# A change to a kernel

A Trainium2 kernel in raw Bass. Each change is traced through the code before it is run; then its result is given, and at the end why.

## The inputs

From the reference program:

~~~python
D_MODEL = 1024
BATCH = 1
SEQ = 256
DEPTH = 2
F32 = jnp.float32
EPS = 1e-6
MEM_LEN = 256
MAX_POS_OFFSET = 1024
SSM_WIDTH = 512
SSM_GROUP = 16
SSM_GROUPS = SSM_WIDTH // SSM_GROUP
SSM_STATE = 64
DT_MIN = 1e-3
DT_MAX = 1e-1
ATT_HEAD_DIM = 64
ATT_SLOTS = 4
DIL_PAIRS = ((128, 1), (512, 4), (2048, 16))
N_DIL = len(DIL_PAIRS)
ATT_HEADS = ATT_SLOTS * N_DIL
ATT_WIDTH = ATT_HEADS * ATT_HEAD_DIM
ATT_OUT = ATT_SLOTS * ATT_HEAD_DIM
BLOCK = 128
ROPE_THETA = 10000.0
X_HEADS = 4
X_HEAD_DIM = 128
X_WIDTH = X_HEADS * X_HEAD_DIM
N_BRANCH = 3
IN_COLS = SSM_WIDTH + 3 * ATT_WIDTH + X_WIDTH + N_BRANCH * D_MODEL
D_FF = 2816
N_EXPERTS = 8
TOP_K = 2
D_FF_EXPERT = 3584
N_DENSE = (DEPTH + 1) // 2
N_MOE = DEPTH // 2
kernel_name = 'hybrid_s5_dilated_memory_moe_block'
~~~

The reference program's inputs, by name, type and shape:

~~~text
x: float32 [1, 256, 1024]
mem: float32 [1, 256, 1024]
positions: int32 [1, 256]
norm_mix: float32 [2, 1024]
w_in: float32 [2, 1024, 6400]
ssm_a_re: float32 [2, 32, 64]
ssm_a_im: float32 [2, 32, 64]
ssm_log_dt: float32 [2, 32]
ssm_b_re: float32 [2, 32, 64, 16]
ssm_b_im: float32 [2, 32, 64, 16]
ssm_c_re: float32 [2, 32, 16, 64]
ssm_c_im: float32 [2, 32, 16, 64]
ssm_d: float32 [2, 512]
ssm_w_glu: float32 [2, 512, 1024]
w_ssm_out: float32 [2, 512, 1024]
att_q_norm: float32 [2, 64]
att_k_norm: float32 [2, 64]
w_att_out: float32 [2, 256, 1024]
norm_mem: float32 [2, 1024]
w_mem_kv: float32 [2, 1024, 1024]
mem_q_norm: float32 [2, 128]
mem_k_norm: float32 [2, 128]
w_mem_out: float32 [2, 512, 1024]
w_o: float32 [2, 1024, 1024]
norm_ffn: float32 [2, 1024]
ffn_w_gate: float32 [1, 1024, 2816]
ffn_w_up: float32 [1, 1024, 2816]
ffn_w_down: float32 [1, 2816, 1024]
moe_w_router: float32 [1, 1024, 8]
moe_w_gate: float32 [1, 8, 1024, 3584]
moe_w_up: float32 [1, 8, 1024, 3584]
moe_w_down: float32 [1, 8, 3584, 1024]
~~~

## The kernel

This version passes the check below. Parts that the changes do not touch are left out, as marked.

~~~python
import math
from contextlib import ExitStack
import numpy as np
import concourse.bass as bass
from concourse import mybir
F32 = mybir.dt.float32
F32R = mybir.dt.float32r
I32 = mybir.dt.int32
ALU = mybir.AluOpType
ACT = mybir.ActivationFunctionType
AX = mybir.AxisListType
P = 128
BANK = 512
NEG = -1e30
EPS = 1e-6
# ... lines 16 to 21 left out
def decoder_trunk(nc, x_in, mem_in, positions, norm_mix, w_in, a_re, a_im, log_dt, b_re, b_im,
# ... lines 23 to 25 left out
    _, SEQ, D = x_in.shape
    MEM = mem_in.shape[1]
    L = norm_mix.shape[0]
    C = SEQ // P
    KD = D // P
    COLS = w_in.shape[2]
    GROUPS, STATE = a_re.shape[1:]
    GCH = b_re.shape[3]
    SSM = GROUPS * GCH
    KS = SSM // P
    NJ = GROUPS * STATE // P
    HD = g_q.shape[1]
    SLOTS = w_att_out.shape[1] // HD
    DIL = (1, 4, 16)
    SPAN = 128
    NG = len(DIL)
    HEADS = NG * SLOTS
    AW = HEADS * HD
    XD = g_mq.shape[1]
    XW = w_mem_kv.shape[2] // 2
    XH = XW // XD
    Q0, K0, V0, MQ0, GATE0 = SSM, SSM + AW, SSM + 2 * AW, SSM + 3 * AW, SSM + 3 * AW + XW
# ... lines 48 to 51 left out
    TILE = 2048
    KT = TILE // BANK
    R = 3
    RM = 6
    H = 3
    KV_TILES, IN_FULL = 4, COLS // BANK
    MIX_TILES = KV_TILES + 2 * IN_FULL + 1 + 2 + 2 + 1 + 2 + 4
# ... lines 59 to 66 left out
    def sem(name):
        if name not in sems:
            sems[name] = ctx.enter_context(nc.semaphore(name))
        return sems[name]
    def buffers(stack):
        return lambda name, shape, dt=F32: stack.enter_context(nc.sbuf_tensor(name, shape, dt))
    with ctx:
# ... lines 74 to 81 left out
        hT = sb("hT", [P, KD, SEQ])
        xT_hi = sb("xT_hi", [P, KD, SEQ], F32R)
        ring_lo = renamed("ring_lo", [P, R, TILE], F32R)
        aT_last = renamed("aT_last", [P, 2, BANK], F32R)
        last_hi, last_lo = aT_last[:, 0], aT_last[:, 1]
        ring = sb("ring", [P, R, TILE])
        ident = sb("ident", [P, P])
        ones = sb("ones", [P, P])
        before = sb("before", [P, P])
        ramp_i = sb("ramp_i", [P, SEQ], I32)
        ramp = sb("ramp", [P, SEQ])
        NPAR = 3 * L * KD + L * KS + 2 * L
# ... lines 94 to 97 left out
        gmq = par[:, NPAR - 2 * L:NPAR].rearrange("p (g l) -> p l g", g=2)
# ... lines 99 to 109 left out
        mb = buffers(mix)
        hi_m = mb("hi_m", [P, 2, TILE], F32R)
        z = mb("z", [P, C, COLS])
        kv = mb("kv", [P, C, 2 * XW])
# ... lines 114 to 116 left out
        gT = mb("gT", [P, KS, SEQ])
        last_ring = ExitStack()
        ring_e = buffers(last_ring)("ring_e", [P, RM, TILE])
        last_ring.close()
        gT_hi = renamed("gT_hi", [P, KS, SEQ], F32R)
        bT = mb("bT", [P, NJ // 4, 2, P])
        gT_lo = renamed("gT_lo", [P, KS, SEQ], F32R)
        cT = mb("cT", [P, NJ, 2, 2 * GCH])
        pos_i = mb("pos_i", [P, C], I32)
        pos = mb("pos", [P, C])
        rgain = mb("rgain", [P, 2, 2, C, HD])
        spT = mb("spT", [P, 8, NJ])
        dt16 = mb("dt16", [NJ, 2])
        rqk = mb("rqk", [P, C, 2 * HEADS])
# ... lines 131 to 136 stand in the diff
        costab = eb("costab", [P, NJ, SEQ])
        sintab = eb("sintab", [P, NJ, SEQ])
        early.close()
        first = ExitStack()
        sb1 = buffers(first)
        invf = sb1("invf", [P, HD // 2])
        dist_i = sb1("dist_i", [P, C, SEQ], I32)
        grid_i = sb1("grid_i", [P, 2, SEQ], I32)
        ang = sb1("ang", [P, C, HD // 2])
        turns = sb1("turns", [P, C, HD // 2])
        first.close()
# ... lines 148 to 155 stand in the diff
        pr = lb("pr", [P, 2, NG * 2 * P])
        pT = lb("pT", [P, NG * 2 * P])
        qmT = lb("qmT", [P, XH, SEQ])
        kmT = lb("kmT", [P, XH, MEM])
        late.close()
        mix.close()
        ffn = ExitStack()
        fb = buffers(ffn)
        hi = fb("hi", [P, H, TILE], F32R)
# ... lines 165 to 190 left out
        def flat(t):
            names = "abcd"[:len(t.shape) - 1]
            return t[:].rearrange(f"p {' '.join(names)} -> p ({' '.join(names)})")
        def spread(a, axis, n):
            a = a.unsqueeze(axis)
            shape = list(a.shape)
            shape[axis] = n
            return a.to_broadcast(shape)
# ... lines 199 to 203 left out
        xT = (xT_hi, xT_lo)
# ... lines 205 to 237 left out
        full = [sem(f"tile_arrived_{r}") for r in range(R)]
        COL_TILES = 2 + IN_FULL + 1 + 2 + 1 + 3 * 2 + 2
        def tile_uses():
# ... lines 241 to 248 left out
                    col += 2 if kind == "two columns" else 1
                    if kind != "transposes":
                        uses.append(("columns_done", col))
            assert col == COL_TILES and len(uses) == MIX_TILES
# ... lines 253 to 259 stand in the diff
        ATT_UNITS = C * SLOTS
        UNITS = ATT_UNITS + C * XH // 2
# ... lines 262 to 268 stand in the diff
        FILL += [("glu", 0), ("glu", 1), (IN_FULL - 1, 0), (IN_FULL - 1, 1), (IN_FULL, 0)]
        AHEAD = len(FILL)
        FILL += [("transposes", 0), ("none", 0)]
        GLU_TILE, LAST_IN, OUT_TILE = 2 * (IN_FULL - 1), 2 * IN_FULL, 2 * IN_FULL + 3
        VALUE_COL = 2 + (IN_FULL - 1) + 2
        SOUT_COL = VALUE_COL + 3
        assert MIX_TILES == KV_TILES + OUT_TILE + 9
        assert (SSM_COLS + 1) * BANK >= GATE0 and len(FILL) == UNITS + 2
        BATCHES = (("ssm", 1), ("h", KD // 2), ("b", 2), ("c", 2), ("u", KS // 2), ("qk", HEADS // 2), ("mem_qk", XH),
                   ("att_out", 1), ("mem_out", XH // 2), ("merged", KD // 2), ("ffn", KD // 2))
# ... lines 279 to 306 left out
        def _(sp):
            def load(n, src, shift=0):
                if n >= R:
                    i = n - R if n < BASE[1] + R else n - R - BASE[1]
                    if MIX_TILES <= i and n < BASE[1] + R:
                        sp.wait_ge(sem("lo_ready"), i - MIX_TILES + 1 + R * shift)
                    else:
                        name, count = USES[i]
                        sp.wait_ge(sem(name), count + (0 if n < BASE[1] + R else {"columns_done": COL_TILES}.get(name, MIDDLE)))
                v = ring[:, n % R, :].rearrange("p (k n) -> p k n", n=src.shape[2])
                sp.dma_start(v, src).then_inc(full[n % R], 16)
# ... lines 318 to 332 left out
            for l in range(L):
                sp.dma_start(gqk[:, l, 0, :], g_q[l:l + 1, :].to_broadcast([P, HD])).then_inc(params, 16)
                sp.dma_start(gqk[:, l, 1, :], g_k[l:l + 1, :].to_broadcast([P, HD])).then_inc(params, 16)
# ... lines 336 to 358 left out
            def load_e(c, src, turn, first=False):
# ... lines 360 to 362 left out
                sp.dma_start(v, src).then_inc(full_e[c % RM], 16)
            def moe_src(e, f, i):
                w = (moe_gate, moe_gate, moe_up, moe_up)[i]
                src = w[0].rearrange("e k n -> (e k) n")[
                    bass.ds(e * D + (i % 2) * KT * P, KT * P), bass.ds(f * BANK, BANK)]
                return src.rearrange("(k p) n -> p k n", p=P)
            def moe_down_src(e, f, i):
                src = moe_down[0].rearrange("e k n -> (e k) n")[
# ... lines 371 to 402 left out
        def _(pool):
            built = sem("pool_chain")
            n = [0]
            def chain(ins):
                n[0] += 1
                ins.then_inc(built, 1)
                pool.wait_ge(built, n[0])
# ... lines 410 to 418 left out
            for i in range(HD // 2):
                nc.gpsimd.memset(invf[:, i:i + 1], float(np.float32(10000.0) ** np.float32(-i / (HD // 2))))
            for c in range(C):
                last = nc.gpsimd.iota(dist_i[:, c, :], pattern=[[-1, SEQ]], base=SEQ + c * P, channel_multiplier=1)
            last.then_inc(sem("consts_ready"), 1)
            for c in range(C):
# ... lines 425 to 433 stand in the diff
                rsqrt_mean(rs[:, 2:2 + C], ss[:, 2:2 + C], D, (sem("x_squared"), 2 * l + 1), sem("x_rs"))
                if l > 0:
                    load_matrices(nc.gpsimd, l)
                if l == 0:
                    pool.wait_ge(sem("grid_ready"), 1)
                    for c in range(C):
                        for g in range(NG):
                            last = nc.gpsimd.affine_select(out=gmask(c, g), in_=gmask(c, g), compare_op=ALU.is_ge, fill=NEG,
# ... lines 442 to 448 stand in the diff
            tr = [0]
            used = [0]
            def batch(ins, wait=None):
                if wait:
                    pe.wait_ge(*wait)
                if tr[0] >= 4:
                    pe.wait_ge(sem("transposed_used"), tr[0] - 3)
                col = 0
                for a in ins:
                    o = ps[0:a.shape[1], 4 + tr[0] % 4, col:col + a.shape[0]]
                    last = nc.tensor.transpose(o, a, ident[0:a.shape[0], 0:a.shape[0]])
                    col += a.shape[0]
                tr[0] += 1
                last.then_inc(sem("transposed"), 1)
            def tile(n, width=BANK):
                pe.wait_ge(full[n % R], 16 * (n // R + 1))
                return ring[:, n % R, :].rearrange("p (k n) -> p k n", n=width)
# ... lines 466 to 468 left out
                return nc.tensor.matmul(o, x_lo, w_hi, start=False, stop=end, skip_group_check=True)
            acc = [0]
            split_tiles = [0]
            def split_weights(n, width=BANK):
# ... lines 473 to 479 stand in the diff
                if acc[0] >= 2 and i == 0:
                    pe.wait_ge(sem("columns_used"), acc[0] - 1)
                split = len(lhs) == 2
                if split:
                    w_hi, w_lo = split_weights(n + i, width)
                else:
                    w = tile(n + i, width)
                for c in range(C):
                    for k in range(k_tile):
                        kk = i * k_tile + k
                        o, t = ps[:, pair + c, 0:width], slice(c * P, (c + 1) * P)
                        first, end = kk == 0, kk == tiles * k_tile - 1
                        if split:
                            last = split_product(o, lhs[0][:, kk, t], lhs[1][:, kk, t], w_hi[:, k, :], w_lo[:, k, :],
                                                 first, end)
                        else:
                            last = nc.tensor.matmul(o, lhs[0][:, kk, t], w[:, k, :], start=first, stop=end,
                                                    skip_group_check=True)
                    if c == 0 and between is not None:
                        between()
                if i < tiles - 1:
                    last.then_inc(sem("middle_tiles_used"), 1)
                else:
                    acc[0] += 1
                    last.then_inc(sem("columns_done"), 1)
# ... lines 505 to 507 left out
            def out_half_part(n, i, half, between=None):
                if i == 0:
                    pe.wait_ge(sem("columns_used"), acc[0] + half - 1)
# ... lines 511 to 520 left out
            def block_pairs(src, k0, k1, wait):
                for k in range(k0, k1, 2):
                    batch([src[:, c, (k + i) * P:(k + i + 1) * P] for i in range(2) for c in range(C)], wait)
            def mixer(l):
# ... lines 525 to 536 left out
                def coefficients():
                    batch([sp16[:, i, :] for i in (6, 7, 10, 11, 2, 3)], (sem("ssm_params"), l + 1))
# ... lines 539 to 548 left out
                n_in = n
# ... lines 550 to 555 left out
                pe.wait_ge(sem("columns_used"), acc[0])
# ... lines 557 to 570 left out
                def state_output(v):
# ... lines 572 to 574 left out
                    for i in range(2):
                        j = 2 * v + i
                        o = 32 * (j % 4)
                        for r in range(2):
                            last = nc.tensor.matmul(ps[o:o + 32, 6 + j // 4 % 2, 0:SEQ],
                                                    cT[:, j, r, :], wv[v % 2][:, i, r, :], start=r == 0, stop=r == 1,
                                                    skip_group_check=True)
                    last.then_inc(sem("y_done"), 1)
                rotated_input(0)
                for v in range(NJ // 2):
                    if v + 1 < NJ // 2:
                        rotated_input(v + 1)
# ... lines 587 to 602 stand in the diff
                        c, hd = (u - ATT_UNITS) // 2, (u - ATT_UNITS) % 2 * 2
                        for i in range(2):
                            last = nc.tensor.matmul(ps[:, 4, i * MEM:(i + 1) * MEM], qmT[:, hd + i, c * P:(c + 1) * P],
                                                    kmT[:, hd + i, :], start=True, stop=True)
                        return last
                    c, s = u // SLOTS, u % SLOTS
                    nk = (c + 1) * P
                    for g in range(NG):
                        hd = g * SLOTS + s
                        o = HD * (hd % 2)
                        bank, col = 4 + g * nk // BANK, g * nk % BANK
                        last = nc.tensor.matmul(ps[:, bank, col:col + nk], qkT[o:o + HD, 0, hd // 2, c * P:(c + 1) * P],
                                                qkT[o:o + HD, 1, hd // 2, 0:nk], start=True, stop=True)
# ... lines 616 to 622 left out
                def weigh_values(u):
                    nb = blocks_of(u)
                    for b in range(nb):
                        if u >= ATT_UNITS:
                            hd, kc = (u - ATT_UNITS) % 2 * 2 + b // 2, b % 2
# ... lines 628 to 638 left out
                for s in range(UNITS + 2):
# ... lines 640 to 652 left out
                    if s < len(FILL):
# ... lines 654 to 658 left out
                        elif t == "transposes":
                            pe.wait_ge(sem("glu_done"), l + 1)
                            pe.wait_ge(sem("columns_used"), acc[0] - 1)
# ... lines 662 to 678 left out
                pe.wait_ge(sem("columns_used"), acc[0])
# ... lines 680 to 685 left out
                for half in range(2):
                    pair = 2 * (acc[0] % 2)
                    pe.wait_ge(sem("columns_used"), acc[0] - 1)
# ... lines 689 to 698 left out
                part(n + 4, 0, 1, omT, KS, between=lambda: block_pairs(merged, 0, KT, (sem("merged_ready"), 2 * l + 1)))
# ... lines 700 to 702 left out
                block_pairs(merged, KT, KD, (sem("merged_ready"), 2 * l + 2))
# ... lines 704 to 706 left out
                out_half_part(n, 1, 1, between=lambda: block_pairs(x, 0, KT, (sem("x_half_ready"), l + 1)))
# ... lines 708 to 712 left out
            def dense():
# ... lines 714 to 759 left out
                block_pairs(x, KT, KD, (sem("x_mixed"), 1))
# ... lines 761 to 769 left out
            def experts():
                block_pairs(x, KT, KD, (sem("x_mixed"), 2))
# ... lines 772 to 786 left out
                def gather(count):
                    pe.wait_ge(sem("dispatch_ready"), count)
# ... lines 789 to 882 left out
        def _(act):
            emptied = [0]
            cols = [0]
            def from_batch(moves):
                act.wait_ge(sem("transposed"), emptied[0] + 1)
                for dst, src, scale in moves(ps[:, 4 + emptied[0] % 4, :]):
                    last = nc.scalar.activation(dst, src, ACT.Copy, scale=scale)
                emptied[0] += 1
                last.then_inc(sem("transposed_used"), 1)
            def pairs(dst, q, gain=None):
                def moves(b):
                    if gain is None:
                        return [(dst[:, q:q + 2, :], b.rearrange("p (k t) -> p k t", k=2), 1.0)]
                    return [(dst[:, q + i, :], b[:, i * SEQ:(i + 1) * SEQ], gain(q + i)) for i in range(2)]
                return moves
            split_tiles = [0]
            def weights_high(l, count=1):
                for _ in range(count):
                    m = split_tiles[0]
                    split_tiles[0] += 1
                    i = SPLIT[m - l * len(SPLIT)]
                    n = BASE[l] + i
# ... lines 905 to 911 stand in the diff
                pair = 2 * (cols[0] % 2)
                for c in range(C):
                    last = nc.scalar.activation(dst[:, c, :], ps[:, pair + c, 0:dst.shape[2]], ACT.Copy,
                                                scale=rs[:, 2 + c:3 + c])
                cols[0] += 1
                last.then_inc(sem("columns_used"), 1)
            def sum_squares(slot, src, done, junk=h):
                for c in range(C):
                    last = nc.scalar.activation(junk[:, c, 0:D], src[:, c, :], ACT.Square,
                                                accum_out=ss[:, slot + c:slot + c + 1])
                last.then_inc(sem(done), 1)
            def mixer(l):
# ... lines 924 to 926 left out
                if l == 0:
                    act.wait_ge(sem("par_transposed"), 1)
                    nc.scalar.activation(par[:], ps[:, 0, 0:NPAR], ACT.Copy).then_inc(sem("par_ready"), 1)
                    act.wait_ge(sem("par_ready"), 1)
                    for q in range(0, KD, 2):
# ... lines 932 to 935 left out
                        for i in range(2):
                            last = nc.scalar.activation(xT_hi[:, q + i, :], b[:, i * SEQ:(i + 1) * SEQ], ACT.Copy,
                                                        scale=gains[:, 1, 0, q + i:q + i + 1])
# ... lines 939 to 960 left out
                if l == 0:
                    act.wait_ge(sem("rope_angle_ready"), 1)
                    nc.scalar.activation(rope[:, 1], ang[:], ACT.Sin)
                    nc.scalar.activation(rope[:, 0], turns[:], ACT.Sin, scale=-1.0,
                                         bias=half_pi[:]).then_inc(sem("rope_ready"), 1)
# ... lines 966 to 969 left out
                for half in range(2):
# ... lines 971 to 975 left out
                    last.then_inc(sem("columns_used"), 1)
# ... lines 977 to 995 left out
                nc.scalar.activation(flat(sintab), flat(sintab), ACT.Sin, scale=TWO_PI)
                nc.scalar.activation(flat(costab), flat(costab), ACT.Sin, scale=-TWO_PI,
                                     bias=half_pi[:]).then_inc(sem("rotation_ready"), 1)
                take_columns(z[:, :, BANK:2 * BANK])
                def head_squares(src, o, dim, heads, sums, scrap):
                    act.wait_ge(sem("columns_used"), cols[0])
                    for c in range(C):
                        for hd in range(heads):
                            last = nc.scalar.activation(scrap(c, hd), src[:, c, o + hd * dim:o + (hd + 1) * dim],
                                                        ACT.Square, accum_out=sums(c, hd))
                    return last
                for n in range(2, SSM_COLS + 1):
                    if n == SSM_COLS:
                        act.wait_ge(sem("y_used"), KS * (l + 1))
# ... lines 1010 to 1015 stand in the diff
                            last = head_squares(z, Q0 + i * AW, HD, HEADS,
                                                lambda c, hd: rqk[:, c, i * HEADS + hd:i * HEADS + hd + 1],
# ... lines 1018 to 1039 stand in the diff
                        act.wait_ge(sem("slot_done"), (UNITS + 2) * l + s + 1)
                        nc.scalar.activation(pT[:, 0:w], flat_banks(6, 2)[:, 0:w], ACT.Copy).then_inc(
                            sem("probsT_ready"), 1)
                    if s < ATT_UNITS:
                        w = NG * (s // SLOTS + 1) * P
                        act.wait_ge(sem("max_ready"), UNITS * l + s + 1)
                        nc.scalar.activation(pr[:, s % 2, 0:w], sc[:, s % 2, 0:w], ACT.Exp, scale=-1.0,
                                             bias=stat[:, s, 0:1], accum_out=stat[:, s, 1:2]).then_inc(
                                                 sem("probs_ready"), 1)
                    elif s < UNITS:
                        c, hd = (s - ATT_UNITS) // 2, (s - ATT_UNITS) % 2 * 2
                        act.wait_ge(sem("max_ready"), UNITS * l + s + 1)
# ... lines 1052 to 1058 stand in the diff
                        weights_high(l)
                    if s < len(FILL):
                        t, i = FILL[s]
                        if t == "glu":
                            if i == 0:
                                act.wait_ge(sem("columns_done"), cols[0] + 1)
                                act.wait_ge(sem("columns_used"), cols[0])
                                pair = 2 * (cols[0] % 2)
                                nc.scalar.activation(sig, ps[:, pair:pair + 2, :], ACT.Sigmoid).then_inc(
                                    sem("columns_used"), 1)
# ... lines 1069 to 1073 left out
                        elif t == "transposes":
                            act.wait_ge(sem("columns_done"), cols[0] + 1)
                            pair = 2 * (cols[0] % 2)
                            nc.scalar.activation(flat(soT_hi), flat_banks(pair, 2), ACT.Copy).then_inc(
# ... lines 1078 to 1085 left out
                act.wait_ge(sem("columns_used"), COL_TILES * l + SOUT_COL - 1)
# ... lines 1087 to 1089 left out
                def operand_high(dst, q):
                    act.wait_ge(sem("transposed"), emptied[0] + 1)
                    b = ps[:, 4 + emptied[0] % 4, :]
                    nc.scalar.activation(dst[:, q:q + 2, :], b.rearrange("p (k t) -> p k t", k=2),
                                         ACT.Copy).then_inc(sem("xT_hi_ready"), 1)
# ... lines 1095 to 1109 left out
            def hi_part(src, src_full, m, shift, after=True):
# ... lines 1111 to 1113 left out
                nc.scalar.activation(hi[:, m % H, :], src, ACT.Copy).then_inc(sem("hi_ready"), 1)
            def dense():
# ... lines 1116 to 1118 left out
                for half in range(2):
                    act.wait_ge(sem("columns_done"), COL_TILES - 1 + half)
                    split(half, 0, False)
                    for q in range(half * KT, (half + 1) * KT, 2):
                        act.wait_ge(sem("transposed"), emptied[0] + 1)
                        b = ps[:, 4 + emptied[0] % 4, :]
                        for i in range(2):
                            last = nc.scalar.activation(hT_hi[:, q + i, :], b[:, i * SEQ:(i + 1) * SEQ], ACT.Copy,
                                                        scale=gains[:, 2, 0, q + i:q + i + 1])
# ... lines 1128 to 1131 left out
                def silu(gate_done, first=False):
                    act.wait_ge(sem("split_used"), gate_done)
                    for c in range(C):
                        o = slice(c * 256, (c + 1) * 256)
                        last = nc.scalar.activation(gate_act[:, o], ps[:, c, 0:256] if first else ps[:, 0, o], ACT.Silu,
                                                    scale=rs[:, 2 + c:3 + c])
                    last.then_inc(sem("silu_done"), 1)
                def act_hi(f, dst=aT_hi):
                    act.wait_ge(sem("actT_done"), f)
                    nc.scalar.activation(dst[:, 0:BANK], ps[:, 2, :], ACT.Copy).then_inc(sem("aT_hi_ready"), 1)
# ... lines 1142 to 1168 left out
            def experts():
# ... lines 1170 to 1186 left out
                def gathered_high(count):
                    act.wait_ge(sem("xe_scaled"), count)
                    nc.scalar.activation(xe_hi[:], xe[:], ACT.Copy).then_inc(sem("xe_hi_ready"), 1)
                def expert(e, gathers, last_one):
# ... lines 1191 to 1198 left out
                    def act_hi(a, down_done, dst=aT_hi):
                        act.wait_ge(sem("actT_done"), a)
                        act.wait_ge(sem("split_used"), down_done)
                        nc.scalar.activation(dst[:, 0:BANK], ps[:, 2, :], ACT.Copy).then_inc(sem("aT_hi_ready"), 1)
# ... lines 1203 to 1224 left out
                    nc.scalar.activation(y_hi[:], flat_banks(4, 2), ACT.Copy).then_inc(sem("y_hi_ready"), 1)
# ... lines 1226 to 1245 left out
        def _(dve):
            done = sem("vector_chain")
            n = [0]
            V = nc.vector
            def chain(ins):
                n[0] += 1
                ins.then_inc(done, 1)
                dve.wait_ge(done, n[0])
            def reduce_angle(r, k, a):
                chain(V.tensor_scalar(k, a, 1 / TWO_PI, ROUND, ALU.mult, ALU.add))
                chain(V.tensor_scalar(k, k, ROUND, None, ALU.subtract))
                chain(V.scalar_tensor_tensor(out=r, in0=k, scalar=-PI_A, in1=a, op0=ALU.mult, op1=ALU.add))
                chain(V.scalar_tensor_tensor(out=r, in0=k, scalar=-PI_B, in1=r, op0=ALU.mult, op1=ALU.add))
                chain(V.scalar_tensor_tensor(out=r, in0=k, scalar=-PI_C, in1=r, op0=ALU.mult, op1=ALU.add))
                chain(V.tensor_scalar(r, r, 3.1415925, -3.1415925, ALU.min, ALU.max))
                return V.scalar_tensor_tensor(out=k, in0=r, scalar=-1.0, in1=r, op0=ALU.mult, op1=ALU.max)
            split_tiles = [0]
            def weights_low(l, count=1):
                for _ in range(count):
                    m = split_tiles[0]
# ... lines 1266 to 1272 stand in the diff
                for q in range(k0, k1, 2):
                    operands[0] += 1
                    dve.wait_ge(sem("xT_hi_ready"), operands[0])
                    b = ps[:, 4 + (batch + q // 2) % 4, :]
                    V.tensor_tensor(dst[1][:, q:q + 2, :], b.rearrange("p (k t) -> p k t", k=2),
                                    dst[0][:, q:q + 2, :].bitcast(F32), ALU.subtract).then_inc(
                                        sem("transposed_used"), 1)
            def memory_low(l, q):
                for k in (q, q + 1):
                    last = V.scalar_tensor_tensor(out=xT_lo[:, k, :], in0=memT[:, k, :], scalar=gains[:, 1, l, k:k + 1],
                                                  in1=xT_hi[:, k, :].bitcast(F32), op0=ALU.mult, op1=ALU.subtract)
                return last
            def scale_rows(dst, src, r0):
# ... lines 1286 to 1319 left out
            def ssm_setup(l):
# ... lines 1321 to 1359 left out
                V.memset(cT[:], 0.0).then_inc(sem("cT_zero"), 1)
# ... lines 1361 to 1391 left out
            def ssm(l):
                dve.wait_ge(sem("rotation_ready"), l + 1)
                for v in range(NJ // 2):
# ... lines 1395 to 1418 left out
                    V.tensor_tensor(w[:, :, 1, :], wa[:, :, 1, :], wb[:, :, 0, :], ALU.add).then_inc(
# ... lines 1420 to 1423 left out
            def skip_path(l, q):
# ... lines 1425 to 1427 left out
                V.scalar_tensor_tensor(out=gT[:, q, :], in0=uT[:, q, :], scalar=dsk[:, l, q:q + 1],
                                       in1=ps[:, 6 + q % 2, 0:SEQ], op0=ALU.mult,
                                       op1=ALU.add).then_inc(sem("y_used"), 1)
            def attention_inputs(l):
                if l == 0:
                    dve.wait_ge(sem("rope_ready"), 1)
                for qk in range(2):
                    for r in range(2):
                        for half in range(2):
                            g = gqk[:, l, qk, half * 32:(half + 1) * 32]
                            last = V.tensor_tensor(rgain[:, qk, r, :, half * 32:(half + 1) * 32], rope[:, r],
                                                   spread(g, 1, C), ALU.mult)
                chain(last)
# ... lines 1441 to 1474 stand in the diff
                        c, hd = (u - ATT_UNITS) // 2, (u - ATT_UNITS) % 2 * 2
                        chain(V.reciprocal(rm2[:, 1, c, hd:hd + 2], rm[:, 1, c, hd:hd + 2]))
                        return V.tensor_tensor(omem[:, c, hd * XD:(hd + 2) * XD].rearrange("p (h d) -> p h d", d=XD),
                                               ps[:, 5, 2 * P:BANK].rearrange("p (h d) -> p h d", d=XD),
                                               spread(rm2[:, 1, c, hd:hd + 2], 2, XD), ALU.mult)
                    c, s = u // SLOTS, u % SLOTS
                    chain(V.reciprocal(stat[:, u, 2:3], stat[:, u, 1:2]))
                    return V.tensor_scalar(oatt[:, c, s * HD:(s + 1) * HD], ps[:, 5, 2 * P:2 * P + HD],
                                           stat[:, u, 2:3], None, ALU.mult)
# ... lines 1484 to 1489 stand in the diff
                    if s < ATT_UNITS:
                        c = s // SLOTS
                        w = NG * (c + 1) * P
                        if s >= 2:
                            dve.wait_ge(sem("probs_ready"), UNITS * l + s - 1)
                        last = V.scalar_tensor_tensor(
                            out=sc[:, s % 2, 0:w], in0=ps[:, 4:6, :].rearrange("p b n -> p (b n)")[:, 0:w],
                            scalar=-HD ** -0.5, in1=mask[:, c * NG * P:c * NG * P + w], op0=ALU.mult, op1=ALU.subtract)
                        last.then_inc(sem("slot_used"), 1)
                        dve.wait_ge(sem("slot_used"), (UNITS + 2) * l + s + 1)
                        V.tensor_reduce(stat[:, s, 0:1], sc[:, s % 2, 0:w], AX.X, ALU.min).then_inc(sem("max_ready"), 1)
                    elif s < UNITS:
                        c, hd = (s - ATT_UNITS) // 2, (s - ATT_UNITS) % 2 * 2
                        last = V.tensor_reduce(rm2[:, 0, c, hd:hd + 2], ps[:, 4, :].rearrange("p (h m) -> p h m", m=MEM),
# ... lines 1504 to 1511 stand in the diff
                        weights_low(l)
                    if s == GLU_AT // 2:
                        dve.wait_ge(sem("gT_hi_ready"), l + 1)
                        V.tensor_tensor(flat(gT_lo), flat(gT), flat(gT_hi).bitcast(F32), ALU.subtract).then_inc(
                            sem("glu_operand_ready"), 1)
                    if s == GLU_AT + 2:
                        dve.wait_ge(sem("columns_used"), COL_TILES * l + VALUE_COL - 1)
                        dve.wait_ge(sem("columns_done"), COL_TILES * l + VALUE_COL)
                        pair = 2 * ((VALUE_COL - 1) % 2)
                        V.tensor_tensor(sout, ps[:, pair:pair + 2, :], sig, ALU.mult).then_inc(sem("columns_used"), 1)
                        dve.wait_ge(sem("columns_used"), COL_TILES * l + VALUE_COL)
                        V.memset(stat[:, 0, 3:4], 0.0).then_inc(sem("glu_done"), 1)
                    if s >= 1 and FILL[s - 1][0] == "transposes":
                        dve.wait_ge(sem("soT_hi_ready"), l + 1)
                        pair = 2 * ((SOUT_COL - 1) % 2)
                        V.tensor_tensor(flat(soT_lo), ps[:, pair:pair + 2, :].rearrange("p b n -> p (b n)"),
                                        flat(soT_hi).bitcast(F32), ALU.subtract).then_inc(sem("columns_used"), 1)
# ... lines 1529 to 1531 left out
            def gated(b, half):
# ... lines 1533 to 1535 left out
                dst = merged[:, :, half * BANK:(half + 1) * BANK] if b == 0 else g
                V.tensor_tensor(dst, ps[:, pair:pair + 2, :], g, ALU.mult).then_inc(sem("columns_used"), 1)
                cols[0] += 1
            def add_branch(b, half):
                o = slice(half * BANK, (half + 1) * BANK)
                dve.wait_ge(sem("columns_used"), cols[0])
# ... lines 1542 to 1546 left out
            def residual(l, half):
# ... lines 1548 to 1551 left out
                V.tensor_tensor(x[:, :, o], ps[:, pair:pair + 2, :], x[:, :, o], ALU.add).then_inc(
                    sem("columns_used"), 1)
                dve.wait_ge(sem("columns_used"), cols[0])
# ... lines 1555 to 1581 left out
                dve.wait_ge(sem("hi_ready"), m + 1 + shift)
                last = V.tensor_tensor(lo[:, m % H, :], src, hi[:, m % H, :].bitcast(F32), ALU.subtract)
                last.then_inc(sem("lo_ready"), 1)
            def act_low(a, hi_=aT_hi, lo_=aT_lo):
                dve.wait_ge(sem("aT_hi_ready"), a)
                V.tensor_tensor(lo_[:, 0:BANK], ps[:, 2, :], hi_[:, 0:BANK].bitcast(F32), ALU.subtract).then_inc(
# ... lines 1588 to 1643 left out
            def route():
# ... lines 1645 to 1666 left out
                V.tensor_tensor(lg[:], lg[:], spread(rstat[:, 0:2], 2, NE), ALU.subtract).then_inc(
# ... lines 1668 to 1686 left out
            def experts():
# ... lines 1688 to 1693 left out
                def scale_gathered(count):
                    dve.wait_ge(sem("gathered"), count)
                    V.tensor_tensor(xe[:], ps[:, 6:8, :].rearrange("p b (k t) -> p (b k) t", t=P),
                                    spread(gains[:, 2, 1, :], 2, P), ALU.mult).then_inc(sem("xe_scaled"), 1)
                def gathered_low(count):
                    dve.wait_ge(sem("xe_hi_ready"), count)
                    V.tensor_tensor(xe_lo[:], xe[:], xe_hi[:].bitcast(F32), ALU.subtract).then_inc(
# ... lines 1701 to 1703 left out
                def add_rows(e_here, e):
                    dve.wait_ge(sem("added"), 4 * e + 1)
                    for c in range(C):
                        for half in range(2):
# ... lines 1708 to 1710 left out
                            V.scalar_tensor_tensor(x[:, c, o], ps[:, ADD_BANKS[i], :],
                                                   gate[:, c, bass.ds(e_here, 1)], x[:, c, o], ALU.mult,
                                                   ALU.add).then_inc(sem("added"), 1)
                def expert(e_here, e, gathers, first_one, last_one):
# ... lines 1715 to 1749 left out
                    V.tensor_tensor(y_lo[:], ps[:, 4:6, :].rearrange("p b n -> p (b n)"), y_hi[:].bitcast(F32),
                                    ALU.subtract).then_inc(sem("y_ready"), 1)
# ... lines 1752 to 1773 left out
                with dve.If(busiest > P):
                    V.tensor_scalar(slot_of[:], slot_of[:], float(P), None, ALU.subtract).then_inc(sem("slots_moved"), 1)
# ... lines 1776 to 1809 left out
~~~

## The check

Each version is built for the chip and then run in the instruction-level simulator with its race detector on. The run must end, and the outputs must be finite and agree with the reference within bounds. A version can fail by a data race, a semaphore race, a deadlock, NaN or inf, wrong values, a read of memory that it has not written, or a refusal by the build. The simulator fills memory that was never written with NaN and refuses most reads of bytes that still belong to an earlier tile.

## Change 1, to the kernel above

~~~diff
--- before.py
+++ after.py
@@ -131,6 +131,7 @@
         rqk2 = mb("rqk2", [P, C, 2 * HEADS])
         rm = mb("rm", [P, 2, C, XH])
         rm2 = mb("rm2", [P, 2, C, XH])
+        scale_mq = mb("scale_mq", [P, C, XH])
         stat = mb("stat", [P, 8, 4])
         early = ExitStack()
         eb = buffers(early)
@@ -148,8 +149,8 @@
         late = ExitStack()
         lb = buffers(late)
         squares = ExitStack()
-        t1 = buffers(squares)("t1", [P, C, 2 * AW])
-        t2 = buffers(squares)("t2", [P, C, 2 * AW])
+        t1 = buffers(squares)("t1", [P, 2, C, AW])
+        t2 = buffers(squares)("t2", [P, 2, C, AW])
         squares.close()
         qkT = lb("qkT", [P, 2, HEADS // 2, SEQ])
         sc = lb("sc", [P, 2, NG * 2 * P])
@@ -253,7 +254,7 @@
             return uses, mid
         USES, MIDDLE = tile_uses()
         SSM_COLS_ = 2 + NJ // 2 // 2
-        SPLIT = [*range(KV_TILES), *range(KV_TILES + 2 * (SSM_COLS_ + 1) + 1, MIX_TILES)]
+        SPLIT = [*range(KV_TILES), *range(KV_TILES + 2 * (SSM_COLS_ + 1), MIX_TILES)]
         def mixer_use(l, i):
             name, count = USES[i]
             return sem(name), count + l * {"columns_done": COL_TILES}.get(name, MIDDLE)
@@ -262,7 +263,8 @@
         SSM_COLS = SSM_COLS_
         wa, wb, wp, *wv = [z[:, i // 3, SSM_COLS * BANK + i % 3 * 4 * SEQ:SSM_COLS * BANK + (i % 3 + 1) * 4 * SEQ]
                            .rearrange("p (i r t) -> p i r t", i=2, r=2) for i in range(5)]
-        SQUARES_AT = (3, 4, 6, 5)
+        SQUARES_AT = (3, 4)
+        MK_SQUARES_AT = 5
         assert Q0 + AW <= 4 * BANK and Q0 + 2 * AW <= 5 * BANK and MQ0 + XW <= 7 * BANK
         FILL = [(t, i) for t in range(SSM_COLS + 1, IN_FULL - 1) for i in range(2)][1:]
         GLU_AT = len(FILL)
@@ -425,9 +427,9 @@
                 chain(nc.gpsimd.memset(gmask(c, 0), 0.0))
                 chain(nc.gpsimd.affine_select(out=gmask(c, 0), in_=gmask(c, 0), compare_op=ALU.is_ge, fill=NEG,
                                               base=SPAN - c * P, pattern=[[1, (c + 1) * P]], channel_multiplier=-1))
-            def rsqrt_mean(dst, src, count, of, done):
+            def rsqrt_mean(dst, src, count, of, done, eps=EPS):
                 pool.wait_ge(*of)
-                chain(nc.gpsimd.tensor_scalar(src, src, 1.0 / count, EPS, ALU.mult, ALU.add))
+                chain(nc.gpsimd.tensor_scalar(src, src, 1.0 / count, eps, ALU.mult, ALU.add))
                 nc.gpsimd.tensor_tensor(dst, src, half_neg[:, 0:src.shape[1]], ALU.pow).then_inc(done, 1)
             rsqrt_mean(rs[:, 0:C], ss[:, 0:C], D, (sem("mem_squared"), 1), sem("mem_rs"))
             for l in range(L):
@@ -442,7 +444,10 @@
                                                            base=c * P, pattern=[[-1, (c + 1) * P]], channel_multiplier=1)
                     last.then_inc(sem("mask_ready"), 1)
                 rsqrt_mean(flat(rqk2), flat(rqk), HD, (sem("qk_squared"), l + 1), sem("qk_rs"))
-                rsqrt_mean(flat(rm2), flat(rm), XD, (sem("mqk_squared"), l + 1), sem("mqk_rs"))
+                rsqrt_mean(rm2[:, 1].rearrange("p c h -> p (c h)"), rm[:, 1].rearrange("p c h -> p (c h)"), XD,
+                           (sem("mk_squared"), l + 1), sem("mk_rs"))
+                rsqrt_mean(flat(scale_mq), rm[:, 0].rearrange("p c h -> p (c h)"), 1, (sem("mq_squared"), l + 1),
+                           sem("mq_rs"), XD * EPS)
                 rsqrt_mean(rs[:, 2:2 + C], ss[:, 2:2 + C], D, (sem("x_squared"), 2 * l + 2), sem("x_rs"))
         @block.tensor
         def _(pe):
@@ -473,7 +478,7 @@
                 m = split_tiles[0]
                 split_tiles[0] += 1
                 pe.wait_ge(sem("mixer_lo_ready"), m + 1)
-                return (hi_m[:, (m + 1) % 2, :].rearrange("p (k n) -> p k n", n=width),
+                return (hi_m[:, m % 2, :].rearrange("p (k n) -> p k n", n=width),
                         ring_lo[:, n % R, :].rearrange("p (k n) -> p k n", n=width))
             def part(n, i, tiles, lhs, k_tile, width=BANK, between=None):
                 pair = 2 * (acc[0] % 2)
@@ -587,16 +592,14 @@
                     part(n_in + 2 * (2 + v // 2), v % 2, 2, (hT,), KT)
                     state_output(v)
                 columns(n_in + 2 * SSM_COLS, 2, (hT,), KT)
-                part(n_in + 2 * (SSM_COLS + 1), 0, 2, (hT,), KT)
-                for qk in range(2):
-                    for i in range(0, HEADS // 2, 2):
-                        o = Q0 + qk * AW + i * P
-                        batch([z[:, c, o + d * P:o + (d + 1) * P] for d in range(2) for c in range(C)],
-                              (sem("qk_ready"), l + 1))
-                for src, o in ((z, MQ0), (kv, 0)):
-                    for i in range(0, XH, 2):
-                        batch([src[:, c, o + (i + d) * XD:o + (i + d + 1) * XD] for d in range(2) for c in range(C)],
-                              (sem("mqk_ready"), l + 1))
+                def head_blocks(src, o, count, wait):
+                    for i in range(0, count, 2):
+                        batch([src[:, c, o + (i + d) * P:o + (i + d + 1) * P] for d in range(2) for c in range(C)], wait)
+                head_blocks(z, Q0, HEADS // 2, (sem("qk_ready"), 2 * l + 1))
+                head_blocks(kv, 0, XH, (sem("mk_ready"), l + 1))
+                head_blocks(z, Q0 + AW, HEADS // 2, (sem("qk_ready"), 2 * l + 2))
+                head_blocks(z, MQ0, XH, (sem("columns_used"), acc[0]))
+                part(n_in + 2 * (SSM_COLS + 1), 0, 2, xT, KT)
                 pe.wait_ge(sem("transposed_used"), tr[0])
                 def scores(u):
                     if u >= ATT_UNITS:
@@ -905,7 +908,7 @@
                     act.wait_ge(full[n % R], 16 * (n // R + 1))
                     if m - l * len(SPLIT) >= 2:
                         act.wait_ge(*mixer_use(l, SPLIT[m - l * len(SPLIT) - 2]))
-                    nc.scalar.activation(hi_m[:, (m + 1) % 2, :], ring[:, n % R, :], ACT.Copy).then_inc(
+                    nc.scalar.activation(hi_m[:, m % 2, :], ring[:, n % R, :], ACT.Copy).then_inc(
                         sem("mixer_hi_ready"), 1)
             def take_columns(dst):
                 act.wait_ge(sem("columns_done"), cols[0] + 1)
@@ -1010,6 +1013,20 @@
                         nc.scalar.activation(flat(gT), flat(gT), ACT.Gelu_apprx_tanh).then_inc(sem("gelu_ready"), 1)
                         act.wait_ge(sem("gelu_ready"), l + 1)
                         nc.scalar.activation(flat(gT_hi), flat(gT), ACT.Copy).then_inc(sem("gT_hi_ready"), 1)
+                        act.wait_ge(sem("mk_squared"), l + 1)
+                        act.wait_ge(sem("mk_rs"), l + 1)
+                        for c in range(C):
+                            for hd in range(XH):
+                                k = kv[:, c, hd * XD:(hd + 1) * XD]
+                                last = nc.scalar.activation(k, k, ACT.Copy, scale=rm2[:, 1, c, hd:hd + 1])
+                        last.then_inc(sem("mk_ready"), 1)
+                        act.wait_ge(sem("qk_squared"), l + 1)
+                        nc.scalar.activation(flat(xT_hi), flat(hT), ACT.Copy).then_inc(sem("input_hi_ready"), 1)
+                        weights_high(l, 2)
+                        for i in range(0, HEADS // 2, 2):
+                            from_batch(pairs(qkT[:, 0], i))
+                        for i in range(0, XH, 2):
+                            from_batch(pairs(kmT, i, lambda k: gmq[:, l, 1:2]))
                     take_columns(z[:, :, n * BANK:(n + 1) * BANK])
                     for i in range(2):
                         if n == SQUARES_AT[i]:
@@ -1018,22 +1035,17 @@
                                                 lambda c, hd: hi_m[:, c, (i * HEADS + hd) * HD:(i * HEADS + hd + 1) * HD])
                             if i == 1:
                                 last.then_inc(sem("qk_squared"), 1)
-                    for i, (src, o) in enumerate(((z, MQ0), (kv, 0))):
-                        if n == SQUARES_AT[2 + i]:
-                            last = head_squares(src, o, XD, XH, lambda c, hd: rm[:, i, c, hd:hd + 1],
-                                                lambda c, hd: xT_hi[:, XH * i + hd, c * XD:(c + 1) * XD])
-                            if i == 0:
-                                last.then_inc(sem("mqk_squared"), 1)
-                act.wait_ge(sem("qk_squared"), l + 1)
-                act.wait_ge(sem("mqk_squared"), l + 1)
-                nc.scalar.activation(flat(xT_hi), flat(hT), ACT.Copy).then_inc(sem("input_hi_ready"), 1)
-                weights_high(l, 2)
-                for qk in range(2):
-                    for i in range(0, HEADS // 2, 2):
-                        from_batch(pairs(qkT[:, qk], i))
-                for dst, g in ((qmT, 0), (kmT, 1)):
-                    for i in range(0, XH, 2):
-                        from_batch(pairs(dst, i, lambda k: gmq[:, l, g:g + 1]))
+                    if n == MK_SQUARES_AT:
+                        head_squares(kv, 0, XD, XH, lambda c, hd: rm[:, 1, c, hd:hd + 1],
+                                     lambda c, hd: xT_hi[:, XH + hd, c * XD:(c + 1) * XD]).then_inc(sem("mk_squared"), 1)
+                for i in range(0, HEADS // 2, 2):
+                    from_batch(pairs(qkT[:, 1], i))
+                for i in range(0, XH, 2):
+                    from_batch(pairs(qmT, i, lambda k: gmq[:, l, 0:1]))
+                head_squares(z, MQ0, XD, XH, lambda c, hd: rm[:, 0, c, hd:hd + 1],
+                             lambda c, hd: cT[:, (c * XH + hd) * 2:(c * XH + hd + 1) * 2].rearrange(
+                                 "p j r c -> p (j r c)")).then_inc(sem("mq_squared"), 1)
+                weights_high(l)
                 for s in range(UNITS + 2):
                     if 1 <= s <= UNITS:
                         w = (4 if s > ATT_UNITS else NG * ((s - 1) // SLOTS + 1)) * P
@@ -1052,7 +1064,7 @@
                         for i in range(2):
                             last = nc.scalar.activation(
                                 pr[:, s % 2, i * MEM:(i + 1) * MEM], ps[:, 4, i * MEM:(i + 1) * MEM], ACT.Exp,
-                                scale=XD ** -0.5, bias=rm[:, 0, c, hd + i:hd + i + 1],
+                                scale=scale_mq[:, c, hd + i:hd + i + 1], bias=rm[:, 0, c, hd + i:hd + i + 1],
                                 accum_out=rm[:, 1, c, hd + i:hd + i + 1])
                         last.then_inc(sem("probs_ready"), 1)
                     if s < AHEAD:
@@ -1266,7 +1278,7 @@
                     split_tiles[0] += 1
                     n = BASE[l] + SPLIT[m - l * len(SPLIT)]
                     dve.wait_ge(sem("mixer_hi_ready"), m + 1)
-                    V.tensor_tensor(ring_lo[:, n % R, :], ring[:, n % R, :], hi_m[:, (m + 1) % 2, :].bitcast(F32),
+                    V.tensor_tensor(ring_lo[:, n % R, :], ring[:, n % R, :], hi_m[:, m % 2, :].bitcast(F32),
                                     ALU.subtract).then_inc(sem("mixer_lo_ready"), 1)
             operands = [0]
             def operand_low(dst, k0, k1, batch):
@@ -1441,34 +1453,29 @@
                 dve.wait_ge(sem("columns_used"), COL_TILES * l + 2 + (Q0 + 2 * AW) // BANK)
                 qk = z[:, :, Q0:Q0 + 2 * AW]
                 by_head = qk.rearrange("p c (h d) -> p c h d", d=HD)
-                mq = z[:, :, MQ0:MQ0 + XW]
-                mk = kv[:, :, 0:XW]
-                for t, r in ((t1, 0), (t2, 1)):
-                    for i in range(2):
+                for i in range(2):
+                    for t, r in ((t1, 0), (t2, 1)):
                         for c in range(C):
                             w = slice(i * AW, (i + 1) * AW)
-                            last = V.tensor_tensor(t[:, c, w].rearrange("p (h d) -> p h d", d=HD),
+                            last = V.tensor_tensor(t[:, i, c, :].rearrange("p (h d) -> p h d", d=HD),
                                                    qk[:, c, w].rearrange("p (h d) -> p h d", d=HD),
                                                    spread(rgain[:, i, r, c, :], 1, HEADS), ALU.mult)
                 chain(last)
-                a = t1[:].rearrange("p c (h d) -> p c h d", d=HD)
-                b = t2[:].rearrange("p c (h d) -> p c h d", d=HD)
+                a, b = (t[:].rearrange("p i c (h d) -> p i c h d", d=HD) for t in (t1, t2))
                 lo_, hi_ = slice(0, HD // 2), slice(HD // 2, HD)
                 dve.wait_ge(sem("qk_squared"), l + 1)
-                V.tensor_tensor(by_head[:, :, :, lo_], a[:, :, :, lo_], b[:, :, :, hi_], ALU.subtract)
-                chain(V.tensor_tensor(by_head[:, :, :, hi_], b[:, :, :, lo_], a[:, :, :, hi_], ALU.add))
                 dve.wait_ge(sem("qk_rs"), l + 1)
-                V.tensor_tensor(by_head, by_head, spread(rqk2[:], 3, HD), ALU.mult).then_inc(sem("qk_ready"), 1)
-                dve.wait_ge(sem("mqk_rs"), l + 1)
-                for i, t in enumerate((mq, mk)):
-                    v = t.rearrange("p c (h d) -> p c h d", d=XD)
-                    last = V.tensor_tensor(v, v, spread(rm2[:, i], 3, XD), ALU.mult)
-                last.then_inc(sem("mqk_ready"), 1)
+                for i in range(2):
+                    hs = slice(i * HEADS, (i + 1) * HEADS)
+                    V.tensor_tensor(by_head[:, :, hs, lo_], a[:, i, :, :, lo_], b[:, i, :, :, hi_], ALU.subtract)
+                    chain(V.tensor_tensor(by_head[:, :, hs, hi_], b[:, i, :, :, lo_], a[:, i, :, :, hi_], ALU.add))
+                    V.tensor_tensor(by_head[:, :, hs], by_head[:, :, hs], spread(rqk2[:, :, hs], 3, HD),
+                                    ALU.mult).then_inc(sem("qk_ready"), 1)
                 dve.wait_ge(sem("input_hi_ready"), l + 1)
                 dve.wait_ge(*mixer_use(l, SPLIT[KV_TILES] - 1))
                 V.tensor_tensor(xT_lo[:], hT[:], xT_hi[:].bitcast(F32), ALU.subtract).then_inc(
                     sem("input_lo_ready"), 1)
-                weights_low(l)
+                weights_low(l, 2)
             def attention(l):
                 def take(u):
                     if u >= ATT_UNITS:
@@ -1484,6 +1491,8 @@
                 if l == 0:
                     dve.wait_ge(sem("mask_ready"), 1)
                 for s in range(UNITS + 2):
+                    if s == GLU_AT // 2:
+                        dve.wait_ge(sem("mq_rs"), l + 1)
                     dve.wait_ge(sem("slot_done"), (UNITS + 2) * l + s + 1)
                     if s >= 2:
                         last = take(s - 2)
@@ -1504,8 +1513,9 @@
                                                AX.X, ALU.max)
                         last.then_inc(sem("slot_used"), 1)
                         dve.wait_ge(sem("slot_used"), (UNITS + 2) * l + s + 1)
-                        V.tensor_scalar(rm[:, 0, c, hd:hd + 2], rm2[:, 0, c, hd:hd + 2], -XD ** -0.5, None,
-                                        ALU.mult).then_inc(sem("max_ready"), 1)
+                        V.scalar_tensor_tensor(out=rm[:, 0, c, hd:hd + 2], in0=rm2[:, 0, c, hd:hd + 2], scalar=-1.0,
+                                               in1=scale_mq[:, c, hd:hd + 2], op0=ALU.mult,
+                                               op1=ALU.mult).then_inc(sem("max_ready"), 1)
                     else:
                         last.then_inc(sem("slot_used"), 1)
                     if s <= AHEAD:
~~~

### Trace

**Step 1. Hunks in order.**
- `scale_mq`: new [P, C, XH] buffer, 32 B per partition.
- `t1`, `t2`: layout [P, C, 2·AW] becomes [P, 2, C, AW], same size.
- `SPLIT`: second range starts one tile earlier. `SQUARES_AT` shrinks; `MK_SQUARES_AT = 5`.
- Pool: `rsqrt_mean` gains `eps`; the joint memory call becomes `mk_rs` on rm[:,1] and `mq_rs` into `scale_mq`.
- PE, ACT, DVE: `hi_m` slot `(m + 1) % 2` becomes `m % 2`.
- PE: batches reordered to Q, mk, K, mq; the first tile of column 7 uses `xT` and comes after them.
- ACT: key scaling, `input_hi_ready`, two highs and the Q and km copies move into n == 6; mq squares use `cT` as scrap; a third high follows.
- DVE: rotation split per q/k, two `qk_ready` increments; memory scaling removed; `weights_low(l, 2)`.
- Attention: `mq_rs` wait at s == GLU_AT // 2; the Exp scale and the max bias use `scale_mq`.

**Step 2. Numbers.** C=2, KD=8, KS=4, NJ=16, HEADS=12, AW=768, XH=4, XD=128, Q0=512, MQ0=2816, COLS=6400, IN_FULL=12, MIX_TILES=40, SSM_COLS=6. FILL has 7+5+2 = 14 = UNITS+2 entries; GLU_AT=7, AHEAD=12.

**Step 3. Do the split counters still agree?** SPLIT was 4 + tiles 19..39 = 25; it is now 4 + tiles 18..39 = 26. ACT: m=4,5 at n == 6 (tiles 18, 19), m=6 before the loop (tile 20), then m=7+s, tile 21+s. The old loop had m=6+s, also tile 21+s. DVE: m=4,5, then m=6+s, tile 20+s, as before. Both engines have made 19 at the loop's end, leaving 7, the old remainder. PE takes m=4 in the moved `part`, then tile 19 at FILL's (7,1). In the loop ACT waits for SPLIT[m-2], which is tile 19+s, unchanged.

**Step 4. Does the slot parity hold across layers?** All three places use `m % 2`. For layer 0, tile i≥19 was in slot i%2 and still is. Layer 1 starts at m=26, slot 0, and its late tiles are now in slot i%2, flipped from before. `hi` of the later stage may overlay `hi_m`; the waits of `hi_part` are left out. Layer 0 already ended with this parity, so no printed line shows a fault. This stays a residual risk.

**Step 5. Can ACT stall at n == 6?** It waits on `y_used`, then its own `mk_squared` (n=5), then `mk_rs`. Pool reaches that after `qk_squared` (n=4), so nothing later is needed. The high of tile 18 needs tile 15 released. The high of tile 19 needs tile 16 released, which is the first half of column 6. PE runs column 6 with acc=8 and waits for columns_used ≥ 7; two kv takes and z columns 0 to 4 give 7 by n=4. It does not need ACT at n=6. The copies of Q wait for PE, which waits for `qk_ready` 2l+1, which DVE gives after `qk_rs` without needing column 6: its wait is columns_used 2+4=6. No cycle there.

**Step 6. Do batch orders match?** PE: Q 3, km 2, K 3, qm 2. ACT: `qkT[:, 0]` 3, `kmT` 2, take column 6, `qkT[:, 1]` 3, `qmT` 2. The total of 10 matches BATCHES, 6+4. The qm batch waits for columns_used ≥ acc[0] = 9, met by ACT's take of column 6, which comes after only the first five copies. The bank wait `tr[0] - 3` lets PE run four ahead. mq spans 2816..3328, in columns 5 and 6, both taken by then.

**Step 7. Is Q written over live rotation scratch?** `squares.close()` returns t1 and t2's space, so qkT (12288 B) lies on t1. qkT[:,0] is 6·256·4 = 6144 B; t1[:,0] is 2·768·4 = 6144 B. ACT writes qkT[:,0] while DVE may still read a[:,1] and b[:,1]. Those lie in t1[:,1] and t2[:,1], i.e. from 6144 and 18432. The halves do not meet; the new layout separates them. K copies wait on `qk_ready` 2l+2, after the last reads of a[:,1]. kmT lies at 31744 and above, past t2's end at 24576; it touches the tail of sintab, whose DVE use precedes `qk_ready`.

**Step 8. Rotation hazards on DVE.** Subtract and chained add precede the multiply that reads both halves; the chain wait follows both, so the read-after-write is covered. The i=1 pass touches other heads. `qk_squared` is waited for before z is overwritten. Free dims are c, h, d: three, legal.

**Step 9. Does PE read `xT` too soon?** The moved `part` has no printed wait on `input_lo_ready`. `split_weights` waits for mixer_lo_ready ≥ 5, incremented by the first `weights_low` after the xT_lo write on the same DVE. The Trainium skill's VectorE page says that a DVE instruction does not start until the previous pipe empties, unless not held; its PSUM page calls that queue strict FIFO. Between these two stands `dve.wait_ge(sem("mixer_hi_ready"), m + 1)`. The kernel itself publishes runs of writes through the last instruction's increment. DVE also waited for `input_hi_ready`, covering xT_hi.

Does xT_lo overwrite a live hT, if the two share space? `mixer_use(l, SPLIT[KV_TILES] - 1)` is now tile 17, the second half of column 6, which is the last `(hT,)` user.

**Step 10. Scrap writes.** n=3,4 squares write both hi_m slots; ACT waits for `qk_squared` before the highs of m=4,5. mk scrap goes to xT_hi at n=5, and `mk_squared` is waited for before xT_hi is refilled. mq scrap takes cT rows (c·4+hd)·2..+2: 0..15, each 2·2·32 = 128 floats = XD. PE's reads of cT ended before `y_used`. gT_lo appears to share cT's space (4096 B each); DVE writes it at s=3, and the wait on `mq_rs` stands at the top of that same trip. Layer 1's memset of cT follows on DVE.

**Step 11. Memory-attention arithmetic.** `scale_mq` = (sum + XD·EPS)^-0.5 = XD^-0.5 · (mean + EPS)^-0.5, so it joins both old factors. The bias is (max · -1) · scale_mq; the factor is positive, so the maximum stays the maximum. Scores have queries on partitions, so a [P,1] scale per c, head is right. The keys keep their norm by ACT's in-place Copy; `gmq` still enters in the copies. ScalarE accepts pointer scale and bias together.

**Step 12. Overwrites of rm and rm2.** Pool alters rm[:,0] in place before `mq_rs`; DVE writes it from s=8, after its s=3 wait. ACT reads scale_mq after `max_ready`, behind that wait. rm2[:,1] is read by ACT before `mk_ready` and reused by DVE in `take` much later. rm[:,1] is rewritten by Exp's accumulator after `mk_rs`. rm2[:,0] now is first written by the max reduction, before its read.

**Step 13. Forecast.** No printed line yields a fault. Riskiest is the early copy into qkT[:,0] over t1, closed by the [P, 2, C, AW] layout with per-half `qk_ready`; next the cT scrap, closed by `dve.wait_ge(sem("mq_rs"), l + 1)`. The hi_m parity at layer 1's end rests on lines left out. A pass is expected.

Verdict before the run: it passes the check (chance of passing: 85 in 100).

### Result

The version passed the check. It also gave the right result on a Trainium2 chip.

## Why change 1 passed

A near version failed with a data race:

~~~text
RaceCondition: Single-core race (core 0)
WRITE(hi) without proper synchronization with prior op READ(hi_m) which is DVE instruction #349, but this WRITE is only synchronized with DVE instructions through #348.
Prior Instruction I-7618 : DVE TensorTensor wait:S[mixer_hi_ready]>=26 out=[dt.float32r@ring_lo_set:[[6144, 128], [1, 2048]]] in=[dt.float32@ring_set:[[6144, 128], [1, 2048]], dt.float32@hi_m_set:[[4096, 128], [1, 2048]]] op=AluOpType.subtract  update:S[mixer_lo_ready]++1
[cut]
~~~

From that version to this one:

~~~diff
--- before.py
+++ after.py
@@ -479,5 +479,5 @@
                 split_tiles[0] += 1
                 pe.wait_ge(sem("mixer_lo_ready"), m + 1)
-                return (hi_m[:, (m + 1) % 2, :].rearrange("p (k n) -> p k n", n=width),
+                return (hi_m[:, m % 2, :].rearrange("p (k n) -> p k n", n=width),
                         ring_lo[:, n % R, :].rearrange("p (k n) -> p k n", n=width))
             def part(n, i, tiles, lhs, k_tile, width=BANK, between=None):
@@ -909,5 +909,5 @@
                     if m - l * len(SPLIT) >= 2:
                         act.wait_ge(*mixer_use(l, SPLIT[m - l * len(SPLIT) - 2]))
-                    nc.scalar.activation(hi_m[:, (m + 1) % 2, :], ring[:, n % R, :], ACT.Copy).then_inc(
+                    nc.scalar.activation(hi_m[:, m % 2, :], ring[:, n % R, :], ACT.Copy).then_inc(
                         sem("mixer_hi_ready"), 1)
             def take_columns(dst):
@@ -1279,5 +1279,5 @@
                     n = BASE[l] + SPLIT[m - l * len(SPLIT)]
                     dve.wait_ge(sem("mixer_hi_ready"), m + 1)
-                    V.tensor_tensor(ring_lo[:, n % R, :], ring[:, n % R, :], hi_m[:, (m + 1) % 2, :].bitcast(F32),
+                    V.tensor_tensor(ring_lo[:, n % R, :], ring[:, n % R, :], hi_m[:, m % 2, :].bitcast(F32),
                                     ALU.subtract).then_inc(sem("mixer_lo_ready"), 1)
             operands = [0]
~~~

The easiest place to break is the end of layer 0's mixer. `SPLIT` grows from 25 to 26 tiles, so the last split tile becomes m = 25. `hi` is the first buffer printed from `ffn` after `mix.close()`, as `hi_m` is the first from `mix`. So `hi` slot 0 likely covers `hi_m` slot 0.

With `(m + 1) % 2`, m = 25 lies in slot 0, and the later `hi[:, m % H, :]` starts its turns at slot 0. The message fits: I-7618 waits for `mixer_hi_ready` >= 26, which is m = 25, and a write of `hi` is ordered only through DVE #348 while that read is #349. The code puts that read in `hi_m` slot 0; the message does not print which slot of `hi` is written, so slot 0 is likely.

With `m % 2` in all three places, m = 25 lies in slot 1 and slot 0 was last read for m = 24. The earlier passing kernel also ended layer 0 in slot 1: m = 24, `(24 + 1) % 2`. That parity protected it.

The rule comes from the message: a write over reused bytes must be ordered after their last read. The waits in `hi_part` are left out; the passing run shows no race on `hi` slot 1.

The trace in hindsight. The forecast was right. Step 4 decided it: it found that tiles keep slot i%2 and that "Layer 0 already ended with this parity", but left the overlay as a "residual risk" without saying that slot 1 last is what protects `hi`. Step 13 then ranked the `qkT` copy and the `cT` scrap as riskier; the near version shows the parity was the real danger.

The counts recompute: 26 tiles, 19 made by the loop's end, 7 left, `hi_m` read last in layer 0 at m = 25, slot 1. Step 4 rested on `hi_part`'s unprinted waits, step 10's "appears" on an unprinted address, and step 9 partly on the kernel's own habit. The result settles these doubts for the simulator's schedule.

To carry over. When a change alters how many tiles pass through an alternating buffer, recompute which slot the last tile uses, and check it against the first write of any later buffer placed on the same bytes.
